# A change to a kernel

A Trainium2 kernel in raw Bass. Each change is traced through the code before it is run; then its result is given, and at the end why.

## The inputs

From the reference program:

~~~python
D_MODEL = 1024
BATCH = 1
SEQ = 256
DEPTH = 2
HEAD_DIM = 64
HEADS_PER_GROUP = 8
DILATION_GROUPS = ((128, 1), (512, 4), (2048, 16))
N_GROUPS = len(DILATION_GROUPS)
N_ATTN_HEADS = N_GROUPS * HEADS_PER_GROUP
QKV_WIDTH = N_ATTN_HEADS * HEAD_DIM
ATTN_OUT = HEADS_PER_GROUP * HEAD_DIM
CONV_WIDTH = D_MODEL
CONV_K = 3
D_FF = ((8 * D_MODEL // 3) + 127) // 128 * 128
IN_WIDTH = 3 * QKV_WIDTH + 3 * CONV_WIDTH + 2 * D_MODEL
NUM_BUCKETS = 32
MAX_DISTANCE = 2048
BLOCK = 128
N_SUB = 3
EPS = 1e-6
NEG_INF = -1e30
DEPTH_2 = 1
CHUNK = 64
N_HEADS = 16
N_KV_HEADS = 4
WINDOW = 128
WINDOW_CHUNKS = WINDOW // CHUNK
N_BUCKETS = 32
MAX_DISTANCE_2 = 128
LRU_WIDTH = D_MODEL
LRU_BLOCKS = 16
LRU_BLOCK = LRU_WIDTH // LRU_BLOCKS
CONV_WIDTH_2 = 4
LRU_C = 8.0
D_FF_2 = 2816
RMS_EPS = 1e-6
Q_W = N_HEADS * HEAD_DIM
KV_W = N_KV_HEADS * HEAD_DIM
IN_W = Q_W + 2 * KV_W + 2 * LRU_WIDTH
N_BRANCHES = 2
NEG_INF_2 = -1e30
_drawn_inputs = setup_inputs
def setup_inputs(seed=0):
    out = dict(first_inputs(seed))
    for name, value in second_inputs(seed + 1).items():
        if name != "x":
            out[name + "_2"] = value
    return out
def setup_inputs(seed=0):
    import zlib
    import numpy as np
    out = dict(_drawn_inputs(seed))
    spreads = {}
    factors = {'rg_a_b_2': 4.374, 'attn_sinks_2': 8.0, 'ffn2_post_g_2': 3.552}
    for name, (base, spread) in spreads.items():
        noise = np.random.default_rng([zlib.crc32(name.encode()), seed]).standard_normal(out[name].shape)
        drawn = base * np.exp(spread * noise) if base else spread * noise
        out[name] = __import__('jax').numpy.asarray(drawn.astype(out[name].dtype))
    for name, factor in factors.items():
        out[name] = (out[name] * factor).astype(out[name].dtype)
    return out
~~~

## The kernel

This version passes the check below. Parts that the changes do not touch are left out, as marked.

~~~python
import itertools
import math
from contextlib import ExitStack
import concourse.bass as bass
from concourse import mybir
F32 = mybir.dt.float32
F32R = mybir.dt.float32r
ALU = mybir.AluOpType
ACT = mybir.ActivationFunctionType
AX = mybir.AxisListType.X
P = 128
T = 256
# ... lines 13 to 15 left out
UC = 256
NG = FF // UC
DEPTH = 2
HD = 64
# ... lines 20 to 22 left out
ADA_UNITS = 3 * D // UC
# ... lines 24 to 87 left out
def ffn_ada(s):
# ... lines 89 to 91 left out
    p0, u0, p1, u1 = phases[s]
    units = [(p0, u) for u in range(u0, 12 if p1 > p0 else u1)] + [(p1, u) for u in range(u1 if p1 > p0 else 0)]
# ... lines 94 to 134 left out
def build(nc, a, out):
    ctx = ExitStack()
    with ctx:
        def sb(name, shape, dt=F32, where=None):
            return (where or ctx).enter_context(nc.sbuf_tensor(name, shape, dt))
        def sem(name):
            return ctx.enter_context(nc.semaphore(name))
        scr1 = nc.dram_tensor("bias_lines_1", (24, 384), F32, kind="Internal").ap()
        scr2 = nc.dram_tensor("bias_lines_2", (16, 384), F32, kind="Internal").ap()
        raw = sb("raw", [P, 4, 2048])
# ... lines 145 to 163 left out
        ident = sb("ident", [P, P])
# ... lines 165 to 179 left out
        with ExitStack() as r:
            B = sb("B", [P, 2, 768], F32, r)
            pT = sb("pT", [P, 768 + 512], F32, r)
            S = sb("S", [P, 2, 768], F32, r)
        with ExitStack() as r:
            c_wide = sb("c_wide", [P, KC, 32], F32, r)
            ada_rows = sb("ada_rows", [P, 2, UC], F32, r)
            quarter = sb("quarter", [P, 1], F32, r)
        with ExitStack() as r:
            w3 = sb("w3", [P, 2, 2048], F32R, r)
# ... lines 190 to 247 left out
        wrg = raw[:, 3, :].rearrange("p (g c f) -> p g c f", g=2, c=KC)
# ... lines 249 to 255 left out
        def raw_of(n):
            w = raw[:, n % 3, :]
            if n in SWAPPED:
                return w.rearrange("p (m e f) -> p m e f", e=2, f=HD)[:, :, ::-1, :]
            return w
        def paired(n, w):
            return w.rearrange("p (m e f) -> p m e f", e=2, f=HD) if n in SWAPPED else w
# ... lines 263 to 268 left out
        PB = ctx.enter_context(nc.psum_tensor("PB", [P, 1024], F32))
        PC = ctx.enter_context(nc.psum_tensor("PC", [P, 2048], F32))
        prod = [PA[:, 0:512], PA[:, 512:1024], PC[:, 1536:2048]]
        both = [PA[:, :], PC[:, 0:1024], PC[:, 1024:2048]]
        MOD = PB[:, 512:528]
        MOD_ROWS = PB[:, 512:1024]
        MOD_COLS = PB[:, 0:512]
        SC = PC[:, 0:1024]
        PT = PB[:, 0:768]
        PT1 = PB[:, :].rearrange("p (e x) -> p e x", e=2)[:, :, 0:6 * HD].rearrange("p e (b q) -> p b e q", b=6)
        OB = PC[:, 1024:1280]
        RA = PB[:, 512:1024]
        RX = PC[:, 1536:2048]
        def first_ada(u):
            home = raw[:, u, :] if u < 4 else early[:, (1, 2, 4, 5)[u - 4], :]
# ... lines 284 to 286 left out
        def pair(i):
            return PB if i % 2 else PA
        def turned(i):
            return pair(i)[:, :].rearrange("p (t x) -> p t x", t=2)[:, :, 0:UC].rearrange("p t (f q) -> p t f q", f=2)
# ... lines 291 to 298 left out
        hi_done, lo_done, unit_done = sem("hi_done"), sem("lo_done"), sem("unit_done")
# ... lines 300 to 313 left out
        sc_done, sc_free = sem("sc_done"), sem("sc_free")
# ... lines 315 to 361 left out
        def parts(block, s):
            if block == 1:
                h = head1(s)
                return [(q1, g * 4 + h // 2, ((h + (g == 1)) % 2) * HD, k1, g * 4 + h // 2, g * 512 + h * HD)
                        for g in SLOTS]
            hp = s // 2
            kv = hp // 2
            return [(q2, hp, e * HD, k2 if kv % 2 == e else k2s, kv // 2, kv * HD)
                    for e in range(2)]
# ... lines 371 to 377 left out
        def _(sp):
            def load(n, *srcs):
# ... lines 380 to 383 left out
                dst = raw[:, n % 3, :].rearrange("p (k f) -> p k f", k=srcs[0].shape[1])
# ... lines 385 to 387 left out
            def load_ada(unit):
# ... lines 389 to 392 left out
                src = ada_v[p // 3][:, :, (p % 3) * 3 * D + u * UC:(p % 3) * 3 * D + (u + 1) * UC]
# ... lines 394 to 404 left out
                sp.dma_start(raw[:, 3, :].rearrange("p (k f) -> p k f", k=KC), src).then_inc(raw_full[3], 16)
            def ffn(s, g_v, u_v, d_v):
                b = BASE[s]
                mid, end = ffn_ada(s)
                def up(i, kh):
                    rows_, c = slice(4 * kh, 4 * kh + 4), slice(i * UC, (i + 1) * UC)
# ... lines 411 to 426 left out
            def tail(s, at, units, srcs, wo, ada):
                for n, (kind, j) in enumerate(units):
                    view, c0, w = srcs[kind]
                    load(BASE[s] + at + n, view[:, :, c0 + j * w:c0 + (j + 1) * w])
# ... lines 431 to 434 left out
            def mixer(s, l):
# ... lines 436 to 441 left out
                for n in range(12):
                    c = n % 2 * QKV + n // 2 * UC
                    load(b + 6 + n, win_v[l][:, :, c:c + UC])
                    if n in MIX_ADA:
                        load_ada(mix_ada(s)[MIX_ADA.index(n) + 1])
                for n in range(12):
                    c = 3 * QKV + n % 3 * D + n // 3 * UC
                    load(b + 18 + n, win_v[l][:, :, c:c + UC])
                    if n + 12 in MIX_ADA:
                        load_ada(mix_ada(s)[MIX_ADA.index(n + 12) + 1])
                tail(s, TAIL_AT1, TAIL1,
                     {"ga": (win_v[l], 3 * QKV + 4 * D, UC), "ya": (wao_v[l], 0, 512),
                      "gc": (win_v[l], 3 * QKV + 3 * D, UC), "yc": (wco_v[l], 0, UC)}, wo_v[l], s + 1)
            for u in range(8):
                sp.dma_start(first_ada(u), ada_v[0][:, :, u * UC:(u + 1) * UC])                    .then_inc(raw_full[u] if u < 4 else ada_in[u - 4], 16)
# ... lines 457 to 461 left out
            for n, c in enumerate([5, 4, 0, 6, 1, 10, 7, 2, 11, 8, 3, 12, 9]):
                load(BASE[7] + n, win2_v[0][:, :, c * UC:(c + 1) * UC])
            load(BASE[7] + 13, wgate2_v[0][:, :, D:D + UC])
            load(BASE[7] + 14, win2_v[0][:, :, 13 * UC:14 * UC])
            tail(7, TAIL_AT2 + 1, TAIL2[1:],
                 {"ga": (wgate2_v[0], D, UC), "ya": (wao2_v[0], 0, UC), "gc": (wgate2_v[0], 0, UC),
                  "yc": (wlru_v[0], 0, UC)}, wo2_v[0], None)
# ... lines 469 to 476 left out
        def _(gp):
            gp.memset(ident[:, :], 0.0).then_inc(const_done, 1)
# ... lines 479 to 486 left out
            gp.affine_select(out=ident[:, :], in_=ident[:, :], compare_op=ALU.not_equal, fill=1.0,
# ... lines 488 to 537 left out
            gp.memset(raw[:, 3, :], 0.0).then_inc(wrg_zero, 1)
            gp.wait_ge(wrg_zero, 1)
            for g, name in enumerate(("rg_a_w_2", "rg_x_w_2")):
                v = a[name].rearrange("l (c e) i j -> (l e) i c j", e=2)
                for e in range(2):
                    gp.dma_start(wrg[e * HD:(e + 1) * HD, g, :, e * HD:(e + 1) * HD], v[e]).then_inc(wrg_full, 16)
# ... lines 544 to 548 left out
        def _(act):
# ... lines 550 to 557 left out
            def ones_wide():
                A(ones_w[:, :], ident[:, :], ACT.Identity, scale=0.0, bias=1.0).then_inc(ones_rdy, 1)
# ... lines 560 to 592 left out
            def first_parts(half):
                c = slice(half * 1024, (half + 1) * 1024)
                if half == 0:
                    act.wait_ge(raw_full[0], RAW_FULL[0])
                A(parts_of(0)[0][:, c], raw[:, 0, c], ACT.Copy).then_inc(hi_done if half else first_high, 1)
# ... lines 598 to 678 left out
            def ffn(s, fo):
                b = BASE[s]
                def silu(i, t):
# ... lines 682 to 685 left out
                    if s - 1 in BARE:
# ... lines 687 to 689 left out
                        A(sg[:, t, :], pair(i)[:, t * 512:t * 512 + UC], ACT.Silu, scale=rstd[:, E:E + 1])\
                            .then_inc(sil_done, 1)
                    else:
                        A(sg[:, t, :], pair(i)[:, t * 512:t * 512 + UC], ACT.Silu).then_inc(sil_done, 1)
# ... lines 694 to 726 left out
            def weights_out(blk, st0, s):
                nb = len(parts(blk, s)) * width(blk, s) // P
# ... lines 729 to 731 left out
                if blk == 1:
                    n1 = 4 if s % 2 else nb
                    if n1 < nb:
                        A(weights_t(s, n1, nb).rearrange("p (b e q) -> p b e q", e=2, q=HD), PT1[:, n1:nb], ACT.Copy)
                    n1 = min(n1, nb)
                    A(weights_t(s, 0, n1).rearrange("p (b e q) -> p b e q", e=2, q=HD), PT1[:, 0:n1], ACT.Copy)\
# ... lines 738 to 740 left out
            def exps(blk, st0, s):
                act.wait_ge(lg_done, st0 + s + 1)
                if blk == 1:
                    L = S[:, s % 2, 0:3 * width(1, s)]
                    A(L, L, ACT.Exp, bias=negm[:, s % 4, 0:1], accum_out=ssum[:, s % 4, 0:1]).then_inc(ex_done, 1)
# ... lines 746 to 909 left out
            def queries(j, o):
                A(q2[:, 2 * j:2 * j + 2, :].rearrange("p c t -> p (c t)"), o, ACT.Copy, scale=HD ** -0.5)\
# ... lines 912 to 990 left out
        def _(dve):
# ... lines 992 to 996 left out
            def low_part(n, half):
                h, l = parts_of(n)
                c = slice(half * 1024, (half + 1) * 1024)
# ... lines 1000 to 1003 left out
                i = V.tensor_tensor(l[:, c], raw[:, n % 3, c], h[:, c].bitcast(F32), ALU.subtract)
# ... lines 1005 to 1013 left out
            def ada_unit(col, w, done):
                o = acc[:, col:col + UC]
# ... lines 1016 to 1020 left out
            def ada(unit):
# ... lines 1022 to 1024 left out
                if n in TWICE:
                    dve.wait_ge(ada_full2, (TWICE.index(n) + 1) * 16)
                    ada_unit(unit[1] * UC, ada_b, ada_used)
                else:
                    dve.wait_ge(raw_full[3], ada_full(n) * 16)
                    ada_unit(unit[1] * UC, raw[:, 3, :].rearrange("p (k f) -> p k f", k=KC), ada_used)
# ... lines 1031 to 1045 left out
            def gates_in(p):
                dve.wait_ge(gate_mm, p + 1)
                dve.wait_ge(gb_full, (p + 1) * 16)
                V.tensor_tensor(gate_b[:, 0:512], PB[:, 0:512], gate_b[:, 0:512], ALU.add)
                V.tensor_tensor(gate_b[:, 512:1024], PB[:, 512:1024], gate_b[:, 512:1024], ALU.add)\
# ... lines 1051 to 1176 left out
                    split(BASE[s + 1] + 1)
                    add_postnorm(s, 1)
                    apply(Aq, 1)
                    behind()
                    split(BASE[s + 1] + 3)
                    recip(("n", Aq, 0))
                    recip(("n", Aq, 1))
                else:
                    early()
                    for t in range(2):
                        add_postnorm(s, t)
                if s < 5 or s == 6:
                    behind()
            def ffn(s, fo, first=None):
                b = BASE[s]
                mid, end = ffn_ada(s)
                def mult(i, t):
                    dve.wait_ge(sil_done, (fo * NG + i) * 2 + t + 1)
                    gate, value = sg[:, t, :], pair(i)[:, t * 512 + UC:(t + 1) * 512]
                    if s - 1 in BARE:
                        E = STAT[("n", s, t)]
                        V.scalar_tensor_tensor(hs[:, t, :], value, rstd[:, E:E + 1], gate, ALU.mult, ALU.mult)\
                            .then_inc(h32_done, 1)
                    else:
                        V.tensor_tensor(hs[:, t, :], value, gate, ALU.mult).then_inc(h32_done, 1)
                def low(i):
                    dve.wait_ge(hH_done, (fo * NG + i) * 2 + 2)
                    V.tensor_tensor(by_tile(hid(cL, i)), turned(i), by_tile(hid(cH, i)).bitcast(F32), ALU.subtract)\
                        .then_inc(hL_done, 2)
                def low_tile(i, t):
                    dve.wait_ge(hH_done, (fo * NG + i) * 2 + t + 1)
                    V.tensor_tensor(by_tile(hid(cL, i))[:, t], turned(i)[:, t], by_tile(hid(cH, i))[:, t].bitcast(F32),
                                    ALU.subtract).then_inc(hL_done, 1)
                if s - 1 not in BARE:
                    split(b + 3)
                mult(0, 0)
                mult(0, 1)
                split(b + 4)
                if first is not None:
                    first()
                for i in range(1, NG - 1):
                    if i > 2 or i == 1 and first is None:
                        ada(mid[i])
                    if i > 1:
                        split(b + 3 * i + 2)
                    low(i - 1)
                    if i == 2:
                        ada(mid[i])
                    if i == 1:
                        split(b + 3 * i + 2)
                    if i == 1 and first is not None:
                        ada(mid[i])
                    split(b + 3 * i + 3)
                    mult(i, 0)
                    mult(i, 1)
                    if i == 6 and s < 6:
                        gates_in(s)
                    ada(end[i])
                    split(b + 3 * i + 4)
                    if i == 5 and s < 6:
                        gate_low(s)
                ada(mid[NG - 1])
                if s == 6:
                    split(b + 32)
                low(NG - 2)
                split(b + (33 if s == 6 else 32))
                mult(NG - 1, 0)
                mult(NG - 1, 1)
                low_tile(NG - 1, 0)
                return lambda: low_tile(NG - 1, 1)
            def logits(blk, st0, s, buse):
                w = width(blk, s)
                h = head1(s) if blk == 1 else s // 2
                dve.wait_ge(sc_done, st0 + s + 1)
                if tile_at(blk, s) == 0 and blk == 1:
                    dve.wait_ge(b_full[h % 2], (buse + h // 2 + 1) * 16)
                elif tile_at(blk, s) == 0:
                    dve.wait_ge(b_rdy, 3 * h + 3)
                if s >= 2:
                    dve.wait_ge(t_done, st0 + s - 1)
# ... lines 1257 to 1263 stand in the diff
                    V.reduce_max(negm[:, s % 4, 0:1], S[:, s % 2, 0:3 * w], AX, negate=True).then_inc(lg_done, 1)
                else:
                    b = B2[:, h % 2]
                    V.tensor_tensor(logits2(s), SC.rearrange("p (g n) -> p g n", g=2)[:, :, 256 - w:257],
                                    b[:, :, ::-1] if w == 256 else b[:, :, w::-1], ALU.add).then_inc(sc_free, 1)
                    dve.drain()
                    V.reduce_max(negm[:, s % 4, :], logits2(s), AX, negate=True).then_inc(lg_done, 1)
            def normalise(blk, st0, s):
                w = width(blk, s)
                dve.wait_ge(ex_done, st0 + s + 1)
                if blk == 1:
                    V.reciprocal(rinv[:, 0:1], ssum[:, s % 4, 0:1])
                    dve.drain()
                    L = S[:, s % 2, 0:3 * w]
                    V.tensor_scalar(L, L, rinv[:, 0:1], None, ALU.mult).then_inc(nm_done, 1)
                else:
                    V.reciprocal(rinv[:, :], ssum[:, s % 4, :])
                    dve.drain()
                    for e in range(2):
                        L = logits2(s)[:, e, 0:w]
                        i = V.tensor_scalar(L, L, rinv[:, e:e + 1], None, ALU.mult)
                    i.then_inc(nm_done, 1)
            def chunk_low(n, c, oH, oL):
                dve.wait_ge(oh_done, n + 1)
                V.tensor_tensor(oL[:, c, :], OB, oH[:, c, :].bitcast(F32), ALU.subtract)\
                    .then_inc(ol_done, 1)
            def tail(s, at, units, banks, to_gate, mH, mL, m32, ya, wide, n0, sg0, per_chunk, ada_):
                sgn = sg0
                b = BASE[s] + at
                for n, (kind, j) in enumerate(units):
                    if ada_ is not None and n in TAIL_ADA:
                        ada((ada_, 5 + TAIL_ADA.index(n)))
                    if n == 0:
                        per_chunk()
                    after(b + n)
                    if kind in ("ga", "gc"):
                        sgn = sgn + 1
                    elif kind == "ya":
                        dve.wait_ge(sg_done, sgn)
                        if wide:
                            for e in range(2):
                                V.scalar_tensor_tensor(ya[:, e * 512:(e + 1) * 512], to_gate("ga", e)[:, :], 1.0,
                                                       banks[n][:, e * 512:(e + 1) * 512], ALU.add, ALU.mult)
                        else:
                            V.scalar_tensor_tensor(ya[:, :], to_gate("ga", j)[:, :], 1.0, banks[n], ALU.add, ALU.mult)
                    else:
                        dve.wait_ge(sg_done, sgn)
                        V.scalar_tensor_tensor(m32[:, :], to_gate("gc", j)[:, :], 1.0, banks[n], ALU.add, ALU.mult)
                        dve.drain()
                        e = (j % 2) if wide else 0
                        V.tensor_tensor(m32[:, :], m32[:, :], ya[:, e * 512:(e + 1) * 512], ALU.add)\
                            .then_inc(m32_done, 1)
                        split(b + n + 3)
                        dve.wait_ge(mH_done, n0 + j + 1)
                        V.scalar_tensor_tensor(mL[:, 2 * j:2 * j + 2, :].rearrange("p c t -> p (c t)"), m32[:, :], 0.5,
                                               mH[:, 2 * j:2 * j + 2, :].rearrange("p c t -> p (c t)").bitcast(F32),
                                               ALU.mult, ALU.subtract).then_inc(mL_done, 1)
                        dve.wait_ge(mL_done, n0 + j + 1)
                    if kind != "yc":
                        split(b + n + 3)
                split(b + len(units) + 3)
            dve.wait_ge(cs_done, 1)
            V.tensor_copy(c_wide[:, :, :], cs[:, :].unsqueeze(2).to_broadcast([P, KC, 32])).then_inc(c_spread, 1)
            def ada_row_copy(u):
                dve.wait_ge(ada_rowed, u + 1)
                if u >= 2:
                    dve.wait_ge(ada_summed, u - 1)
                V.tensor_copy(ada_rows[:, u % 2, :], (PB[:, 0:UC], PA[:, 512:512 + UC])[u % 2]).then_inc(ada_copied, 1)
            for u in range(8):
                ada_row_copy(u)
                if u == 1:
                    dve.wait_ge(rowsT, 1)
                    V.tensor_copy(vec[:, :], PA[:, 0:384]).then_inc(vec_done, 1)
                if u == 3:
                    normed(0, 0)
                if u == 5:
                    normed(0, 1)
            mods(0)
            low_part(0, 0)
            lows(0, 0, (0,))
# ... lines 1344 to 1374 left out
            def mixer(s, l):
# ... lines 1376 to 1415 left out
                for j in range(4):
                    c = b + 18 + 3 * j
                    logits(1, st0, 4 * j, l * 4)
# ... lines 1419 to 1423 left out
                    logits(1, st0, 4 * j + 1, l * 4)
# ... lines 1425 to 1429 left out
                    logits(1, st0, 4 * j + 2, l * 4)
                    split(c + 3)
                    normalise(1, st0, 4 * j + 2)
                    logits(1, st0, 4 * j + 3, l * 4)
# ... lines 1434 to 1467 left out
            V.memset(SC.rearrange("p (g n) -> p g n", g=2)[:, :, 256:257], 0.0)
# ... lines 1469 to 1521 left out
            for hu in range(2 * len(SPREAD)):
# ... lines 1523 to 1527 left out
                if r < 2 and m < 8:
                    logits(2, 32, 2 * m + r, 8)
# ... lines 1530 to 1554 left out
        def _(pe):
            MM = nc.tensor.matmul
            def arrive(n):
                pe.wait_ge(lo_done, n + 1)
            def mm3(o, n, c0, w, xh, xl, first, last):
                wh, wl = parts_of(n)
                MM(o, wh[:, c0:c0 + w], xl, start=first, stop=False, skip_group_check=True)
                MM(o, wl[:, c0:c0 + w], xh, start=False, stop=False, skip_group_check=True)
                return MM(o, wh[:, c0:c0 + w], xh, start=False, stop=last, skip_group_check=True)
            def tok3(o, n, c0, w, xh, xl, first, last):
                wh, wl = parts_of(n)
                MM(o, xl, wh[:, c0:c0 + w], start=first, stop=False, skip_group_check=True)
                MM(o, xh, wl[:, c0:c0 + w], start=False, stop=False, skip_group_check=True)
                return MM(o, xh, wh[:, c0:c0 + w], start=False, stop=last, skip_group_check=True)
# ... lines 1569 to 1572 left out
            def half(n, o, m, xh, xl, nk=KC, cw=UC):
# ... lines 1574 to 1577 left out
            def unit(n, o, xh, xl, nk=KC, cw=UC):
# ... lines 1579 to 1582 left out
            def unit_both(n, o):
                arrive(n)
                wh, wl = parts_of(n)
                for m in range(2):
                    for kk in range(KC):
                        c = slice(kk * UC + m * P, kk * UC + (m + 1) * P)
                        MM(o[:, m * 512:(m + 1) * 512].rearrange("p (e t) -> p e t", e=2), wh[:, c], nn[:, :, kk, :],
                           start=kk == 0, stop=False, skip_group_check=True)
                        i = MM(o[:, m * 512:m * 512 + T], wl[:, c], nh[:, kk, :], start=False, stop=kk == KC - 1,
                               skip_group_check=True)
# ... lines 1593 to 1611 left out
            def mod_rows(p):
                pe.wait_ge(ada_used, ada_no(p, 7) + 1)
                pe.wait_ge(ones_rdy, (p + 1) // 3 + 1)
                for q in range(4):
                    i = MM(MOD_ROWS[32 * q:32 * q + 32, :], ones_w[:, 0:32].bitcast(F32),
                           acc[:, q * 512:(q + 1) * 512], start=True, stop=True, skip_group_check=True)
                i.then_inc(mod_rowed, 1)
            def mod_turn(p):
                pe.wait_ge(mod_copied, p)
                for c in range(4):
                    i = nc.tensor.transpose(MOD_COLS[:, c * P:(c + 1) * P], acc[:, c * P:(c + 1) * P], ident[:, :])
                i.then_inc(mod_done, 1)
            def gate_sums(p):
                pe.wait_ge(gate_l, p + 1)
                pe.wait_ge(ones_rdy, (p + 1) // 3 + 1)
                for h in range(2):
                    o, c = PB[:, h * 512:(h + 1) * 512], slice(h * 512, (h + 1) * 512)
                    MM(o, ones_w[:, :], gate_lo[:, c], start=True, stop=False, skip_group_check=True)
                    i = MM(o, ones_w[:, :], gate_hi[:, c], start=False, stop=True, skip_group_check=True)
                i.then_inc(gate_mm, 1)
            def turn_x(Aq, t):
                bare = Aq - 1 in BARE
                src = x[:, t, :] if bare else norm_tiles(Aq)[0]
                for h in range(2):
# ... lines 1636 to 1639 left out
                    for c in range(4 * h, 4 * h + 4):
                        i = nc.tensor.transpose(PC[:, t * D + c * P:t * D + (c + 1) * P], src[:, c * P:(c + 1) * P],
                                                ident[:, :])
                    i.then_inc(tn_done, 1)
            def ffn(s, fo, first=None):
                b = BASE[s]
                def up(i, kh, t, Aq=None, mid=None):
                    n = b + up_unit(i, kh)
                    m = wide(n, pair(i)[:, t * 512:(t + 1) * 512], kh, t, kh == 0, kh == 1, Aq, mid)
                    if t:
                        m.then_inc(unit_done, 1)
                    elif kh:
                        m.then_inc(gu0_done, 1)
                def turn_h(i, t):
                    pe.wait_ge(h32_done, (fo * NG + i) * 2 + t + 1)
                    for f in range(2):
                        m = nc.tensor.transpose(turned(i)[:, t, f], hs[:, t, f * P:(f + 1) * P], ident[:, :])
                    m.then_inc(hT_done, 1)
                def down(i, t, h):
                    n = b + down_unit(i)
                    arrive(n)
                    pe.wait_ge(hL_done, (fo * NG + i) * 2 + (t + 1 if i == NG - 1 else 2))
                    for f in range(2):
                        m = tok3(PC[:, t * D + h * 512:t * D + (h + 1) * 512], n, f * D + h * 512, 512,
                                 tile_of(hid(cH, i), f, t), tile_of(hid(cL, i), f, t), i == 0 and f == 0, i == NG - 1 and f == 1)
                    if (t, h) == (1, 1):
                        m.then_inc(unit_done, 1)
                    elif i == NG - 1:
                        m.then_inc(d_done, 1)
                up(0, 0, 0, s)
                up(0, 1, 0, s, (lambda: turn_x(s, 1)) if s else None)
                up(0, 0, 1, s)
                up(0, 1, 1, s)
                if first is not None:
                    first()
                for i in range(1, NG):
                    if i == 7 and s < 6:
                        pe.wait_ge(gate_rdy, s + 1)
                    up(i, 0, 0)
                    up(i, 0, 1)
                    turn_h(i - 1, 0)
                    turn_h(i - 1, 1)
                    up(i, 1, 0)
                    up(i, 1, 1)
                    if i < NG - 1:
                        if i == 6 and s < 6:
                            pe.wait_ge(hL_done, (fo * NG + i - 1) * 2 + 2)
                            gate_sums(s)
                        if i == 1 and first is not None:
                            pe.wait_ge(lines_sb, 1)
                        for t in range(1 if i == NG - 2 and s != 6 else 2):
                            for h in range(2):
                                down(i - 1, t, h)
                i = NG - 1
                down(i - 1, 0, 0)
                turn_h(i, 0)
                down(i - 1, 0, 1)
                down(i, 0, 0)
                down(i, 0, 1)
                turn_h(i, 1)
                if s < 5:
                    mod_rows(s + 1)
                for n in range(2 if s == 6 else 0, 4):
                    down(i - 2 + n // 2, 1, n % 2)
                    if n == 2 and s < 5:
                        mod_turn(s + 1)
                        turn_x(s + 1, 0)
                if s == 5:
                    turn_x(s + 1, 0)
                down(i, 1, 0)
                down(i, 1, 1)
                if s == 6:
                    turn_x(s + 1, 0)
            def logits(blk, st0, s):
                w, t, ps = width(blk, s), tile_at(blk, s), parts(blk, s)
                if s >= 1:
                    pe.wait_ge(sc_free, st0 + s)
                for g in SLOTS if blk == 1 else range(2):
                    qt, qc, p0, kt, kc, _ = ps[g]
                    c0 = g * 256 if blk == 1 else g * 512 + 256 - w
# ... lines 1720 to 1725 stand in the diff
                    pe.wait_ge(pt_done, st0 + s)
                w = width(blk, s)
                nb = w // P
                for b in range(len(parts(blk, s)) * nb):
                    if blk == 1:
                        for e in range(2):
                            r = slice(e * HD, (e + 1) * HD)
                            i = nc.tensor.transpose(PT1[:, b, e], S[r, s % 2, b * P:(b + 1) * P], ident[r, r])
                    else:
                        c0 = b // nb * (w + 1) + b % nb * P
                        i = nc.tensor.transpose(PT[:, b * P:(b + 1) * P], S[:, s % 2, c0:c0 + P], ident[:, :])
                i.then_inc(t_done, 1)
            def attend(t, groups, last):
                o = OB[:, t * P:(t + 1) * P]
                for n, blocks in enumerate(zip(*groups)):
                    for e, (v, p) in enumerate(blocks):
                        i = MM(o[e * HD:(e + 1) * HD, :], v, p, start=n == 0, stop=n == last, skip_group_check=True)
                i.then_inc(av_done, 1)
            def attend1(st0, l, pair):
                pe.wait_ge(pt_done, st0 + 2 * pair + 2)
                if pair % 2 == 0 and pair:
                    pe.wait_ge(ol_done, l * 4 + pair // 2)
                nb = 1 + pair % 2
                groups = [[(v1[:, kb, part[5]:part[5] + HD], weights_block(e, g * nb + kb))
                           for g, part in enumerate(parts(1, 2 * pair + e)) for kb in range(nb)] for e in range(2)]
                attend(pair % 2, groups, 3 * nb - 1)
            def attend2(s):
                pe.wait_ge(pt_done, 32 + s + 1)
                if s % 2 == 0 and s:
                    pe.wait_ge(ol_done, 8 + s // 2)
                nb = 1 + s % 2
                groups = [[(v2[:, kb, part[5]:part[5] + HD], weights_block(s, e * nb + kb))
                           for kb in range(nb)] for e, part in enumerate(parts(2, s))]
                attend(s % 2, groups, nb - 1)
            def tail(s, at, units, banks, oH, oL, wide_, first_unit, nka, taken, first_yc=None):
                for n, (kind, j) in enumerate(units):
                    k = BASE[s] + at + n
                    if n == 0:
                        first_unit(k, banks[n])
                    elif kind in ("ga", "gc"):
                        unit(k, banks[n], nh, nl)
                    elif kind == "ya":
                        pe.wait_ge(ol_done, taken)
                        unit(k, banks[n], oH, oL, nk=nka, cw=512 if wide_ else UC)
                    elif j == 0 and first_yc is not None:
                        first_yc(k, banks[n])
                    else:
                        unit(k, banks[n], cH, cL)
            def out_proj(s, mH, mL, n0):
                b = BASE[s] + UNITS[STAGES[s]] - 4
                def part(j, t):
                    arrive(b + j)
                    pe.wait_ge(mL_done, n0 + j + 1)
                    for h in range(2):
                        for kk in range(2):
                            m = tok3(PC[:, t * D + h * 512:t * D + (h + 1) * 512], b + j, kk * D + h * 512, 512,
                                     tile_of(mH, 2 * j + kk, t), tile_of(mL, 2 * j + kk, t),
                                     j == 0 and kk == 0, j == 3 and kk == 1)
                        if j == 3 and (t, h) != (1, 1):
                            m.then_inc(d_done, 1)
                    if t:
                        m.then_inc(unit_done, 1)
                for j in range(4):
                    part(j, 0)
                pe.wait_ge(m32_done, n0 + 4)
                if s < 5:
                    mod_rows(s + 1)
                for j in range(3):
                    part(j, 1)
                    if j == 1 and s < 5:
                        mod_turn(s + 1)
                    if j == 1:
                        turn_x(s + 1, 0)
                part(3, 1)
            ADA_ROWS = (PB[:, 0:UC], PA[:, 512:512 + UC])
            pe.wait_ge(const_done, 8)
            pe.wait_ge(c_full, 16)
            MM(PA[:, 512:512 + KC], crow[:, :], ident[0:KC, 0:KC], start=True, stop=True).then_inc(c_turned, 1)
            pe.wait_ge(const_done, 13)
            pe.wait_ge(c_spread, 1)
            def rows_turned():
                pe.wait_ge(in_full, 18 * 16)
                for r in range(3):
                    i = nc.tensor.transpose(PA[:, r * P:(r + 1) * P], rows[:, r, :], ident[:, :])
                i.then_inc(rowsT, 1)
            def ada_products(u):
                w = first_ada(u)
                pe.wait_ge(raw_full[u] if u < 4 else ada_in[u - 4], 16)
                if u >= 2:
                    pe.wait_ge(ada_copied, u - 1)
                for k in range(KC):
                    q = k % 4
                    i = MM(ADA_ROWS[u % 2][32 * q:32 * q + 32, :], c_wide[:, k, :], w[:, k, :],
                           start=k < 4, stop=k >= 4, skip_group_check=True)
                i.then_inc(ada_rowed, 1)
            def ada_sums(u):
                pe.wait_ge(ada_copied, u + 1)
                for f in range(2):
                    i = MM(MOD[:, 2 * u + f:2 * u + f + 1], ada_rows[:, u % 2, f * P:(f + 1) * P], quarter[:, 0:1],
                           start=True, stop=True, skip_group_check=True)
                if u == 7:
                    i.then_inc(mod_done, 1)
                else:
                    i.then_inc(ada_summed, 1)
            for u in range(8):
                ada_products(u)
                if u:
                    ada_sums(u - 1)
                if u == 1:
                    rows_turned()
                if u == 4:
                    turn_x(0, 0)
# ... lines 1838 to 1843 stand in the diff
                    MM(PC[0:8, n * 512:n * 512 + 384], relt1[:, g * 8:(g + 1) * 8], oneh1[:, g * 384:(g + 1) * 384],
                       start=True, stop=True)
                MM(PC[0:16, 1536:1920], relt2[:, :], oneh2[:, :], start=True, stop=True).then_inc(lines_mm, 1)
            def mixer(s, l):
                b = BASE[s]
                def value(n, t, Aq=None, mid=None):
                    m = wide(b + n, pair(1 - n // 2 % 2)[:, t * 512:(t + 1) * 512], n % 2, t, n % 2 == 0, n % 2 == 1,
                             Aq, mid)
                    if t:
                        m.then_inc(unit_done, 1)
                value(0, 0, s)
                value(1, 0, s, lambda: turn_x(s, 1))
                value(0, 1, s)
                value(1, 1, s)
                for n in range(2, 6):
                    if n == 4:
                        pe.wait_ge(v_done, l * 3 + 1)
                    value(n, 0)
                    value(n, 1)
                for n in range(12):
                    if n == 0:
                        pe.wait_ge(v_done, l * 3 + 2)
                    unit_both(b + 6 + n, both[n % 3])
                    if n == 5:
                        pe.wait_ge(v_done, l * 3 + 3)
                        gate_sums(s)
                st0 = l * STEPS
                pe.wait_ge(gate_rdy, s + 1)
                for j in range(4):
                    c = b + 18 + 3 * j
                    for u in range(3):
                        arrive(c + u)
                        half(c + u, prod[u], 0, nh, nl)
                        if j == 0 and u < 2:
                            pe.wait_ge(qk_done, 12 * l + 11 + u)
# ... lines 1879 to 1885 stand in the diff
                        else:
                            attend1(st0, l, 2 * j)
                            turn_weights(1, st0, 4 * j + 2)
                        half(c + u, prod[u], 1, nh, nl).then_inc(unit_done, 1)
# ... lines 1890 to 1896 stand in the diff
                def first_unit(k, o):
                    arrive(k)
                    half(k, o[:, 0:512], 0, nh, nl)
                    turn_weights(1, st0, 15)
                    half(k, o[:, 0:512], 1, nh, nl).then_inc(unit_done, 1)
                    attend1(st0, l, 7)
                tail(s, TAIL_AT1, TAIL1, BANK1, oH1, oL1, True, first_unit, 4, l * 4 + 4)
                out_proj(s, mH1, mL1, l * 4)
            for l in range(DEPTH):
                ffn(3 * l, 2 * l, None if l else bias_lines)
                mixer(3 * l + 1, l)
                ffn(3 * l + 2, 2 * l + 1)
            ffn(6, 4)
            b = BASE[7]
            def values2(t, Aq):
                arrive(b)
                for k in range(KC):
                    need(Aq, t, k)
                    m = tok3(prod[0][:, t * UC:(t + 1) * UC], b, k * UC, UC, tile_of(nh, k, t), tile_of(nl, k, t),
                             k == 0, k == KC - 1)
                return m
            values2(0, 7)
            turn_x(7, 1)
            values2(1, 7).then_inc(unit_done, 1)
            unit(b + 1, prod[1], nh, nl)
            unit(b + 2, prod[2], nh, nl)
            def bank_free(u):
                if u == 0:
                    pe.wait_ge(kq_done, 1)
                elif u == 13:
                    pe.wait_ge(lru_a, 3 * 3 + 1)
                elif SPREAD[u - 2] == "c":
                    pe.wait_ge(cp_done, (u - 2) // 3 + 1)
                elif SPREAD[u - 2] == "q":
                    pe.wait_ge(kq_done, (u - 2) // 3 + 3)
                elif SPREAD[u - 2] == "g":
                    pe.wait_ge(gc_done, (u - 2) // 3 + 1)
                else:
                    pe.wait_ge(sg_done, 17)
            for hu in range(2 * len(SPREAD)):
                u, m = divmod(hu, 2)
                k, o = b + 3 + u, prod[(u + 1) % 2 if u < 13 else 2]
                if m == 0:
                    arrive(k)
                    if u != 1:
                        bank_free(u)
                for kk in range(KC):
                    i = mm3(o[:, m * T:(m + 1) * T], k, kk * UC + m * P, P, nh[:, kk, :], nl[:, kk, :],
                            kk == 0, kk == KC - 1)
                if m == 1:
                    i.then_inc(unit_done, 1)
                p, r = divmod(hu, 3)
                if r == 0 and 1 <= p <= 8:
                    turn_weights(2, 32, 2 * p - 1)
                    attend2(2 * p - 2)
                if r == 1 and 1 <= p <= 8:
                    attend2(2 * p - 1)
                if r < 2 and p < 8:
                    if hu == 0:
                        pe.wait_ge(ks_done, 1)
                    if r == 0 and p % 2 == 0:
                        pe.wait_ge(kq_done, 2 + p // 2)
                    logits(2, 32, 2 * p + r)
                if r == 2 and p < 8:
                    turn_weights(2, 32, 2 * p)
                for j in range(4):
                    if hu == CONV_AT[j] + 2:
                        if j == 0:
                            pe.wait_ge(wrg_full, 4 * 16)
                        pe.wait_ge(xc_done, j + 1)
                        for e in range(2):
                            MM(RA[:, e * T:(e + 1) * T], wrg[:, 0, 2 * j + e, :], xc[:, e * T:(e + 1) * T],
                               start=True, stop=True, skip_group_check=True)
                            g = MM(RX[:, e * T:(e + 1) * T], wrg[:, 1, 2 * j + e, :], xc[:, e * T:(e + 1) * T],
                                   start=True, stop=True, skip_group_check=True)
                        g.then_inc(rg_mm, 1)
            def first_unit(k, o):
                pe.wait_ge(ol_done, 16)
                unit(k, o, oH2, oL2)
            def first_recurrent(k, o):
                arrive(k)
                for m in range(2):
                    for kk in range(KC):
                        if m == 0 and kk == 6:
                            pe.wait_ge(lru_v, 6 * 4)
                        i = mm3(o[:, m * T:(m + 1) * T], k, kk * UC + m * P, P, cH[:, kk, :], cL[:, kk, :],
# ... lines 1983 to 2021 left out
~~~

## The check

Each version is built for the chip and then run in the instruction-level simulator with its race detector on. The run must end, and the outputs must be finite and agree with the reference within bounds. A version can fail by a data race, a semaphore race, a deadlock, NaN or inf, wrong values, a read of memory that it has not written, or a refusal by the build. The simulator fills memory that was never written with NaN and refuses most reads of bytes that still belong to an earlier tile.

## Change 1, to the kernel above

~~~diff
--- before.py
+++ after.py
@@ -1257,7 +1257,11 @@
                 if blk == 1:
                     L = S[:, s % 2, 0:3 * w].rearrange("p (g n) -> p g n", g=3)
                     b = B[:, h % 2, :].rearrange("p (g n) -> p g n", g=3)
-                    V.scalar_tensor_tensor(L, SC[:, 0:768].rearrange("p (g n) -> p g n", g=3)[:, :, 0:w], HD ** -0.5,
+                    if w == 256:
+                        raw = SC[:, 0:768].rearrange("p (g n) -> p g n", g=3)
+                    else:
+                        raw = SC.rearrange("p (g n) -> p g n", g=8)[:, slice(7, 2, -2) if s % 2 else slice(0, 5, 2)]
+                    V.scalar_tensor_tensor(L, raw, HD ** -0.5,
                                            b[:, :, ::-1] if w == 256 else b[:, :, 127::-1], ALU.mult, ALU.add)\
                         .then_inc(sc_free, 1)
                     dve.drain()
@@ -1720,6 +1724,15 @@
                     i = MM(SC[:, c0:c0 + w], qt[p0:p0 + HD, qc, t * P:(t + 1) * P], kt[p0:p0 + HD, kc, 0:w],
                            start=True, stop=True, skip_group_check=True)
                 i.then_inc(sc_done, 1)
+            def logits_pair(st0, s):
+                if s:
+                    pe.wait_ge(sc_free, st0 + s)
+                for e, g in ((0, 0), (0, 2), (0, 1), (1, 0), (1, 2), (1, 1)):
+                    qt, qc, p0, kt, kc, _ = parts(1, s + e)[g]
+                    c0 = 896 - g * 256 if e else g * 256
+                    i = MM(SC[:, c0:c0 + P], qt[p0:p0 + HD, qc, 0:P], kt[p0:p0 + HD, kc, 0:P],
+                           start=True, stop=True, skip_group_check=True)
+                i.then_inc(sc_done, 2)
             def turn_weights(blk, st0, s):
                 pe.wait_ge(nm_done, st0 + s + 1)
                 if s >= 1:
@@ -1838,6 +1851,8 @@
                 if u == 6:
                     turn_x(0, 1)
             ada_sums(7)
+            for n in range(14):
+                MM(PB[:, 0:UC], ident[:, :], ada_rows[:, 1, :], start=True, stop=True, skip_group_check=True)
             def bias_lines():
                 pe.wait_ge(rel_full, 4 * 16)
                 for n, g in enumerate(SLOTS):
@@ -1879,7 +1894,7 @@
                         if u == 0:
                             if j:
                                 turn_weights(1, st0, 4 * j - 1)
-                            logits(1, st0, 4 * j)
+                            logits_pair(st0, 4 * j)
                         elif u == 1:
                             turn_weights(1, st0, 4 * j)
                             logits(1, st0, 4 * j + 2)
@@ -1890,7 +1905,6 @@
                         if u == 0:
                             if j:
                                 attend1(st0, l, 2 * j - 1)
-                            logits(1, st0, 4 * j + 1)
                         elif u == 1:
                             turn_weights(1, st0, 4 * j + 1)
                             logits(1, st0, 4 * j + 3)
~~~

### Trace

1. Hunks in order.
 - DVE `logits`, blk 1: for w = 128 the read becomes a strided pick of eight 128-column blocks of SC, through a new local name `raw`.
 - New PE helper `logits_pair`: six matmuls into SC, one `sc_done` increment of 2, one wait on `sc_free`.
 - PE preamble: 14 matmuls from `ident` and `ada_rows[:, 1, :]` into `PB[:, 0:UC]`, after `ada_sums(7)`.
 - PE mixer: `logits(1, st0, 4 * j)` becomes `logits_pair(st0, 4 * j)`.
 - PE mixer, second slot: `logits(1, st0, 4 * j + 1)` is removed.

2. Which steps have w = 128? `attend1` uses `nb = 1 + pair % 2`, so pairs 2j (steps 4j, 4j+1) have one key block and pairs 2j+1 have two. So steps 4j and 4j+1 take the new branch, and 4j+2, 4j+3 keep the read of `SC[:, 0:768]` with w = 256.

3. Do the written and read columns agree?
 - e = 0 writes `g * 256`: 0, 256, 512. The even step reads blocks `slice(0, 5, 2)` = 0, 2, 4, which are columns 0, 256, 512.
 - e = 1 writes `896 - g * 256`: 896, 640, 384. The odd step reads `slice(7, 2, -2)` = 7, 5, 3, which are 896, 640, 384.
 - Slots 0, 1, 2 line up with L and the bias in order. The six written blocks are disjoint. The read is [P, 3, 128] like L.
 - A backward step is already taken on an operand by `b[:, :, 127::-1]`; here the step is -256 elements inside the partition, and dim 0 stays the partition. PSUM supplies only one tensor input, as the PSUM page of the Trainium skill requires.

4. Does the local `raw` hide the SBUF tensor? Assignment makes it local to DVE `logits` only. The blk 2 branch never names it, and `low_part` is another function. Both w branches assign it before use.

5. Do the matmul operands stay the same? For 4j and 4j+1 the tile is 0 (both belong to pair 2j, whose one key block is the first), so `0:P` replaces `t * P:(t + 1) * P`, and keys `0:P` replace `0:w`. `parts(1, s + e)[g]` is indexed by slot, as `ps[g]` was. The heads share chunk `h // 2`, and the old second call also stood before the `qk_done` wait of u = 1, so no chunk is read earlier than the u = 0 wait, 12l+11, allows. That wait also releases `both[1]` = `PC[:, 0:1024]`, since unit 10 is the last to use it. Columns 768 to 1023 lie in that range too.

6. Row tiles into one bank: contraction is 64 rows at p0 = 0 or 64, and the PSUM page of the Trainium skill forbids two row tiles in one bank at the same time. SLOTS is not printed. The literal order 0, 2, 1 fits a SLOTS of (0, 2, 1), putting group 1 in slot 2; the passing layout, with slots 0 and 1 sharing bank 0, needs the same.
 - e = 0, even head: slots 0 and 1 have p0 = 0 in bank 0; slot 2 has p0 = 64 in bank 1.
 - e = 1, odd head: slots 0 and 1 have p0 = 64 at 896 and 640, bank 1; slot 2 has p0 = 0 at 384, bank 0.
 - Bank 0 therefore sees only rows 0 to 63 and bank 1 only rows 64 to 127. The mirrored columns give exactly that separation. Each matmul is its own start/stop group, so clearing bits loses no partial sum.

7. Semaphores, l = 0, j = 0. The pair at s = 0 has no wait, as before; `sc_done` goes 0 to 2. DVE step 0 waits for 1, step 1 for 2. MATMULs complete in program order (TensorE page of the Trainium skill), so the last one's increment covers all six. DVE raises `sc_free` to 1, then 2. `logits(…, 2)` waits `sc_free` 2, so SC is not overwritten between the two reads. Its increment takes `sc_done` to 3, step 3 to 4.
 Middle, j = 2: the pair at s = 8 waits `sc_free` 8, steps 0 to 7 read; `sc_done` becomes 10. Last, j = 3: wait 12, `sc_done` 14, then 15, 16. For l = 1 the totals start at 16 and repeat.

8. Can the earlier second step deadlock? The dropped wait was `sc_free` at 4j+1; nothing new is waited for. DVE's `t_done` wait of step 4j+1 needs `turn_weights(4j - 1)`, issued on PE before the pair. `attend1` of 2j-1 keeps its place and writes OB in bank 2 of PC. This closes by removal: PE waits on strictly less.

9. The 14 matmuls. `ada_rows[:, 1, :]` is last written by `ada_row_copy(7)`; `ada_sums(7)` waits `ada_copied` 8, so it is initialised. `PB[:, 0:UC]` was last read by the copy for u = 6, also covered by that 8. `mods(0)` follows `mod_done`, whose columns MOD start at 512: the other PB bank. The next printed writer of PB's first bank is `up(1, …)` on the same queue, with start set. Operands are both F32, 256 columns fit one bank, and the result is never consumed.

10. Does `ada_rows` still own its bytes? It sits in an ExitStack beside `w3` and beside B, pT, S; these appear to share addresses. `c_wide` takes 8*32*4 = 1024 bytes, so `ada_rows[:, 1, :]` is at about 2048 to 3071 of the region, inside `w3[:, 0, :]` columns 512 to 767. The old last read was `ada_sums(7)`, announced by `mod_done`; the 14 reads come after that increment. A writer of w3 ordered only by `mod_done` would race with them. A writer ordered by completion of a stage-0 unit would not, because that unit's matmuls follow the 14 on PE.
 Which holds? `parts_of` and the ACT splits are left out. `first_ada` parks weights in `early` slots 1, 2, 4, 5, leaving 0 and 3, which suggests three hi/lo pairs elsewhere and w3 as a further pair used later. DVE's `split(b + 3)` precedes `mult(0, 0)`, so its guard is the doubtful one. The printed lines do not show it, so no race is established. B and S are first touched in the mixer, after whole ffn units.

11. Weighing. The pairing is consistent in columns, banks, row tiles and counts. The riskiest new access is the read of `ada_rows[:, 1, :]` after `mod_done`; its data is closed by `pe.wait_ge(ada_copied, u + 1)`, but its release to w3 rests on unprinted lines and would show as a data race if it is wrong. No printed line makes it wrong, so the forecast is a pass with moderate confidence.

Verdict before the run: it passes the check (chance of passing: 60 in 100).

### Result

The version failed with a data race.

~~~text
RaceCondition: Single-core race (core 0)
WRITE(w3) without proper synchronization with prior op READ(ada_rows) which is PE instruction #114, but this WRITE is only synchronized with PE instructions through #100.
Prior Instruction I-7560 :  PE Matmult out=[dt.float32@PB_set:[[1024, 128], [1, 256]]] in=[dt.float32@ada_rows_set+256:[[512, 128], [1, 256]], dt.float32@ident_set:[[128, 128], [1, 128]]] start_tensor_calc=True stop_tensor_calc=True tile_size=(128, 128) tile_position=(0, 0) 
Current Instruction I-1237 : ACT Activation wait:S[raw_full0]>=80 out=[dt.float32r@w3_set:[[4096, 128], [1, 2048]]] in=[dt.float32@raw_set:[[8192, 128], [1, 2048]], 0, 1, 0] func=ActivationFunctionType.Copy  update:S[hi_done]++1
~~~

## Trying a fix

Step 10 named this hazard, though it forecast a pass: ACT's I-1237 writes `w3`, ordered only through PE #100; read #114 of `ada_rows` lies 14 later, matching the added loop. The repair must supply a moving operand outside the reused bytes; `ident` also leaves `mod_done` undelayed.

~~~diff
--- before.py
+++ after.py
@@ -1852,6 +1852,6 @@
                     turn_x(0, 1)
             ada_sums(7)
-            for n in range(14):
-                MM(PB[:, 0:UC], ident[:, :], ada_rows[:, 1, :], start=True, stop=True, skip_group_check=True)
+            for n in range(28):
+                MM(PB[:, 0:P], ident[:, :], ident[:, :], start=True, stop=True, skip_group_check=True)
             def bias_lines():
                 pe.wait_ge(rel_full, 4 * 16)
~~~

`ident` is allocated outside the reused stacks, and PE already reads it in the preamble, so `ada_sums(7)` is again the last reader of `ada_rows`. Twenty-eight products of 128 columns keep the total at 3584. They stay inside the PB columns whose earlier read `ada_copied` 8 covers. The remaining risk is a fault in the paired logits that the early race hid; its columns and counts agree, so a pass is likely. Chance of passing: 85 in 100.

The patched version passed the check.

The pass confirms that moving the loop's reads from `ada_rows` to `ident` removes the race, and that the pairing, which the first message stopped short of testing, passes with it (the patched version was not run on a chip). The patch cures the fault and adds no order; it keeps 3584 columns but doubles the matmuls. The moving operand did not have to change: placing the loop before the increment of `ada_sums(7)`, behind `ada_copied` 8, would also order the reads, with `mod_done` raised after the loop (not run).

## Why change 1 failed

A buffer may be reused by another engine only after its last read has been announced to the next writer; a later read on the engine that announced it is not covered. Before the change, the reads of `ada_sums(7)` came last, and its `i.then_inc(mod_done, 1)` announced them.

On a chip the same order is missing, since engines synchronize only through semaphores; the products are never consumed, so likely no output would change (not run).

The trace in hindsight. Step 10 found the overlap, the bytes and the condition, "A writer of w3 ordered only by `mod_done` would race with them", and then closed on "The printed lines do not show it". It looked for a guard at `split(b + 3)`, a DVE call, guessed that w3 was "a further pair used later", and left open whether its first writer stands behind a feed-forward unit.

The printed code pointed the other way. The loop has no `then_inc`, so the next printed PE signals after it are `gu0_done`, from `up(0, 1, 0, …)`, and `unit_done`, from `up(0, 0, 1, s)`, in the first ffn. Weight splits must run ahead of the very units whose matmuls consume them, so a split that prefetches weights for one of the first units need not wait on those signals. The ACT lines that write `w3` are left out; the message alone shows that this writer is ordered only through #100, which by count is the last product of `ada_sums(7)`.

Step 11 repeats the error by letting an access whose release rests on unseen lines count towards a pass. Step 9 checked the data's arrival and the PB bank, and both were sound; the patched version still writes that bank and passes.

To carry over. When a change adds a read after a buffer's last announced use, and the buffer shares its bytes with a later one, find an increment at or after the new read for which the next owner's first write waits, directly or through other engines; if another engine makes that write and there is no such increment, the read is unordered.
